# A change to a kernel

A Trainium2 kernel in Tile. Each change is traced through the code before it is run; then its result is given, and at the end why.

## The inputs

From the reference program:

~~~python
D_MODEL = 1024
BATCH = 1
SEQ = 256
DEPTH = 2
N_BRANCH = 4
BRANCH_W = D_MODEL // 4
POOL_WINDOWS = (2, 4, 8, 16)
POOL_GW = BRANCH_W // len(POOL_WINDOWS)
CONV_W = 3
DA_HEADS = 4
DA_HEAD_DIM = BRANCH_W // (2 * DA_HEADS)
DA_V_DIM = 2 * DA_HEAD_DIM
ROPE_THETA = 10000.0
Q_BLOCK = 128
SG_CHUNK = 128
SG_GROUPS = 4
SG_GW = BRANCH_W // SG_GROUPS
N_GROUPS = 4
EXPERTS_PER_GROUP = 4
N_EXPERTS = N_GROUPS * EXPERTS_PER_GROUP
TOP_K = 2
EXPERT_HIDDEN = 256
IN_COLS = BRANCH_W + 3 * BRANCH_W + 3 * BRANCH_W + 2 * BRANCH_W + N_BRANCH * D_MODEL
LN_EPS = 1e-5
NEG_INF = -1e30
DEEPNORM_ALPHA = (2 * DEPTH) ** 0.25
DEEPNORM_BETA = (8 * DEPTH) ** -0.25
kernel_name = 'hybrid_gated_pool_conv_diffattn_sgmlp_hmoe'
_drawn_inputs = setup_inputs
def setup_inputs(seed: int = 0) -> dict:
    key = jax.random.key(seed)
    ks = jax.random.split(key, 32)
    f32 = jnp.float32
    L = DEPTH
    def nrm(k, shape, scale):
        return jax.random.normal(k, shape, f32) * scale
    return {
        'x': nrm(ks[0], (BATCH, SEQ, D_MODEL), 1.0),
        'w_in': nrm(ks[1], (L, D_MODEL, IN_COLS), D_MODEL ** -0.5),
        'pool_w': nrm(ks[2], (L, len(POOL_WINDOWS), POOL_GW, POOL_GW), POOL_GW ** -0.5),
        'pool_scale': 1.0 + nrm(ks[3], (L, BRANCH_W), 0.02),
        'conv_w': nrm(ks[4], (L, CONV_W, BRANCH_W), CONV_W ** -0.5),
        'lam_q1': nrm(ks[5], (L, DA_HEAD_DIM), 0.1),
        'lam_k1': nrm(ks[6], (L, DA_HEAD_DIM), 0.1),
        'lam_q2': nrm(ks[7], (L, DA_HEAD_DIM), 0.1),
        'lam_k2': nrm(ks[8], (L, DA_HEAD_DIM), 0.1),
        'subln_g': 1.0 + nrm(ks[9], (L, DA_V_DIM), 0.02),
        'sg_ln_g': 1.0 + nrm(ks[10], (L, BRANCH_W), 0.02),
        'sg_ln_b': nrm(ks[11], (L, BRANCH_W), 0.02),
        'sg_w': nrm(ks[12], (L, SG_GROUPS, SG_CHUNK, SG_CHUNK), SG_CHUNK ** -0.5),
        'sg_b': 1.0 + nrm(ks[13], (L, SG_GROUPS, SG_CHUNK), 0.02),
        'w_branch': nrm(ks[14], (L, N_BRANCH, BRANCH_W, D_MODEL), BRANCH_W ** -0.5),
        'w_o': nrm(ks[15], (L, D_MODEL, D_MODEL), D_MODEL ** -0.5 * DEEPNORM_BETA),
        'ln1_g': 1.0 + nrm(ks[16], (L, D_MODEL), 0.02),
        'ln1_b': nrm(ks[17], (L, D_MODEL), 0.02),
        'w_rg': nrm(ks[18], (L, D_MODEL, N_GROUPS), D_MODEL ** -0.5),
        'b_rg': nrm(ks[19], (L, N_GROUPS), 0.01),
        'w_re': nrm(ks[20], (L, N_GROUPS, D_MODEL, EXPERTS_PER_GROUP), D_MODEL ** -0.5),
        'b_re': nrm(ks[21], (L, N_GROUPS, EXPERTS_PER_GROUP), 0.01),
        'w_gate': nrm(ks[22], (L, N_EXPERTS, D_MODEL, EXPERT_HIDDEN), D_MODEL ** -0.5),
        'w_up': nrm(ks[23], (L, N_EXPERTS, D_MODEL, EXPERT_HIDDEN), D_MODEL ** -0.5),
        'w_down': nrm(ks[24], (L, N_EXPERTS, EXPERT_HIDDEN, D_MODEL), EXPERT_HIDDEN ** -0.5 * DEEPNORM_BETA),
        'ln2_g': 1.0 + nrm(ks[25], (L, D_MODEL), 0.02),
        'ln2_b': nrm(ks[26], (L, D_MODEL), 0.02),
    }
def setup_inputs(seed=0):
    import zlib
    import numpy as np
    out = dict(_drawn_inputs(seed))
    spreads = {}
    factors = {'pool_scale': 8.0,
     'lam_q1': 3.562,
     'lam_k1': 3.184,
     'lam_q2': 3.397,
     'lam_k2': 6.155,
     'subln_g': 7.321,
     'sg_ln_g': 31.405,
     'sg_ln_b': 29.984,
     'sg_b': 21.436,
     'b_rg': 6.313,
     'b_re': 25.624}
    for name, (base, spread) in spreads.items():
        noise = np.random.default_rng([zlib.crc32(name.encode()), seed]).standard_normal(out[name].shape)
        drawn = base * np.exp(spread * noise) if base else spread * noise
        out[name] = __import__('jax').numpy.asarray(drawn.astype(out[name].dtype))
    for name, factor in factors.items():
        out[name] = (out[name] * factor).astype(out[name].dtype)
    return out
~~~

## The kernel

This version passes the check below. Parts that the changes do not touch are left out, as marked.

~~~python
import math
from contextlib import ExitStack
import numpy as np
import concourse.bass as bass
import concourse.tile as tile
from concourse import mybir
from concourse._compat import with_exitstack
F32 = mybir.dt.float32
F32R = mybir.dt.float32r
BF16 = mybir.dt.bfloat16
I32 = mybir.dt.int32
AF = mybir.ActivationFunctionType
OP = mybir.AluOpType
AX = mybir.AxisListType
L = 2
S = 256
D = 1024
P = 128
KD = D // P
ALPHA = (2 * L) ** 0.25
EPS = 1e-5
NU = 81
SCALE = 32 ** -0.5
RAW = 4
SPL = 8
CAP = 64
NE = 16
AHEAD = RAW + SPL
FIRST_E = 33
C_COS, C_SIN, C_RC, C_IOTA, C_PERM, C_ID, C_REV, C_15 = 0, 256, 512, 1024, 1280, 1408, 1536, 1540
C_N = 1556
W_PS, W_CW, W_SB, W_R, W_WS, W_PW, W_G1, W_B1 = 0, 2, 8, 12, 172, 684, 940, 948
W_N = 956
B_SUB, B_SG, B_SBB, B_R, B_LAM = 0, 256, 512, 768, 788
B_N = 916
def unit_names():
    n = [("p", c) for c in ("u", "vv", "v", "q", "k", "pool", "gb", "gc", "h")]
    for half in range(2):
        for bi, br in enumerate((0, 1, 3, 2)):
            n += [("t", br, half, 0), ("t", br, half, 1)]
            if bi % 2 == 0:
                n.append(("b", br, {0: 1, 3: 2}[br], half))
    n += [("o", kh, half) for kh in range(2) for half in range(2)]
    n += [("g", e, kh) if kh < 2 else ("d", e) for e in range(NE) for kh in range(3)]
    return n
@with_exitstack
def trunk(ctx: ExitStack, tc: tile.TileContext, x, xT, wu, rows, brow, lnp, cst, ut, out):
    nc = tc.nc
    V, A, G, T = nc.vector, nc.scalar, nc.gpsimd, nc.tensor
    dp = ctx.enter_context(tc.tile_pool(name="dp", bufs=1, space=bass.MemoryType.DRAM))
    x2d = dp.tile([P, 2, D], F32, name="x2d")
    cp = ctx.enter_context(tc.tile_pool(name="cp", bufs=1))
    raw_p = ctx.enter_context(tc.tile_pool(name="raw", bufs=RAW))
    sp_p = ctx.enter_context(tc.tile_pool(name="sp", bufs=SPL))
    mp = ctx.enter_context(tc.tile_pool(name="mp", bufs=1))
    big = ctx.enter_context(tc.tile_pool(name="big", bufs=1))
    sm = ctx.enter_context(tc.tile_pool(name="sm", bufs=2))
    ps_mm = ctx.enter_context(tc.tile_pool(name="ps_mm", bufs=3, space=bass.MemoryType.PSUM))
    ps_dn = ctx.enter_context(tc.tile_pool(name="ps_dn", bufs=3, space=bass.MemoryType.PSUM))
    ps_sm = ctx.enter_context(tc.tile_pool(name="ps_sm", bufs=2, space=bass.MemoryType.PSUM))
    uid = [0]
    def nm(s):
        uid[0] += 1
        return f"{s}{uid[0]}"
    def f32(ap):
        return ap.bitcast(F32)
    def split(src, hi, lo):
        A.copy(hi, src)
        V.tensor_tensor(lo, src, f32(hi), op=OP.subtract)
    def psum():
        return ps_mm.tile([P, 512], F32, tag="mm", name=nm("mm"))
    def psum2():
        return [ps_dn.tile([P, 512], F32, tag="dn", name=nm("dn")) for _ in range(2)]
    def psums():
        return ps_sm.tile([P, 512], F32, tag="sm", name=nm("ps"))
    class Unit:
        def __init__(self, l, i, pieces=1, raw=None):
            self.raw = raw if raw is not None else raw_p.tile([P, 2048], F32, tag="raw", name=nm("raw"))
            for q in range(pieces):
                c = slice(q * 2048 // pieces, (q + 1) * 2048 // pieces)
                nc.sync.dma_start(self.raw[:, c], wu[l * NU + i][:, c])
            self.parts = {}
        def half(self, q):
            if q not in self.parts:
                hl = sp_p.tile([P, 2, 1024], F32R, tag="sp", name=nm("sp"))
                hi, lo = hl[:, 0], hl[:, 1]
                split(self.raw[:, q * 1024:(q + 1) * 1024], hi, lo)
                self.parts[q] = (hi, lo)
            return self.parts[q]
        def views(self, q, k):
            w = 1024 // k
            hi, lo = self.half(q)
            return [(hi[:, i * w:(i + 1) * w], lo[:, i * w:(i + 1) * w]) for i in range(k)]
    def load_xT():
        xr = raw_p.tile([P, 2048], F32, tag="raw", name=nm("xr"))
        thi = big.tile([P, KD, S], F32R, tag="thi", name=nm("thi"))
        tlo = big.tile([P, KD, S], F32R, tag="tlo", name=nm("tlo"))
        for q in range(2):
            nc.sync.dma_start(xr[:, q * 1024:(q + 1) * 1024], xT[:, q * 1024:(q + 1) * 1024])
            split(xr[:, q * 1024:(q + 1) * 1024].rearrange("p (k t) -> p k t", t=S),
                  thi[:, q * 4:q * 4 + 4, :], tlo[:, q * 4:q * 4 + 4, :])
        return thi, tlo
# ... lines 103 to 107 left out
    cs = cp.tile([P, C_N], F32, name="cs")
    nc.sync.dma_start(cs, cst)
    utb = cp.tile([P, 2, P], BF16, name="utb")
    nc.sync.dma_start(utb, ut)
    oneb = cp.tile([P, P], BF16, name="oneb")
    G.memset(oneb, 1.0)
    onef = cp.tile([P, P], F32, name="onef")
# ... lines 115 to 118 left out
    iota = cs[:, C_IOTA:C_IOTA + 256]
# ... lines 120 to 123 left out
    identb = cp.tile([P, P], BF16, name="identb")
    G.tensor_copy(identb, ident)
    maskb = utb[:, 1, :]
    def rstd_of(var, n, tag):
        v = sm.tile([P, n], F32, tag=tag + "v", name=nm("v"))
        V.tensor_scalar(v, var, EPS, None, op0=OP.add)
        y = sm.tile([P, n], F32, tag=tag + "y", name=nm("y"))
        V.tensor_scalar(y.bitcast(I32), v.bitcast(I32), -0.5, 1597463007.0, op0=OP.mult, op1=OP.add)
        hv = sm.tile([P, n], F32, tag=tag + "hv", name=nm("hv"))
        V.tensor_scalar(hv, v, -0.5, None, op0=OP.mult)
        for _ in range(3):
            a = sm.tile([P, n], F32, tag=tag + "a", name=nm("a"))
# ... lines 136 to 140 left out
            y2 = sm.tile([P, n], F32, tag=tag + "y2", name=nm("y2"))
            V.scalar_tensor_tensor(y2, a, 1.5, y, op0=OP.add, op1=OP.mult)
            y = y2
        return y
    def three(ps, pairs, first=True, last=True):
        n = len(pairs) * 3
        i = 0
        for ah, al, bh, bl in pairs:
            for a, b in ((ah, bh), (al, bh), (ah, bl)):
                T.matmul(ps, a, b, start=(first and i == 0), stop=(last and i == n - 1))
                i += 1
    def halves(src, dst_of, t, after):
        for q in range(2):
            tp = psums()
            for k in range(4):
                T.transpose(tp[:, k * P:(k + 1) * P], src[:, t, (q * 4 + k) * P:(q * 4 + k + 1) * P], ident)
            after(q, tp.rearrange("p (k c) -> p k c", k=4))
    def stats(src, tag, w):
        st = sm.tile([P, len(src), 6], F32, tag=tag + "st", name=nm("st"))
        for i, s_ in enumerate(src):
            V.bn_stats(st[:, i, :], s_)
        mv = sm.tile([P, 2], F32, tag=tag + "mv", name=nm("mv"))
        V.bn_aggr(mv, st)
        return mv, rstd_of(mv[:, 1:2], 1, tag)
    def manual():
        return tc.manual_schedule(engines={mybir.EngineType.PE, mybir.EngineType.Activation, mybir.EngineType.DVE})
    HS = [slice(0, 512), slice(512, 1024)]
    def load_norm(l, i):
        r = []
        for j in range(2):
            r.append(mp.tile([P, D], F32, tag="gate", bufs=2, name=nm("lnp")))
            nc.sync.dma_start(r[j], lnp[l, i + j].partition_broadcast(P))
        return r
    def residual(x1, t, half, ps):
        V.scalar_tensor_tensor(x1[:, t, HS[half]], x1[:, t, HS[half]], ALPHA, ps, op0=OP.mult, op1=OP.add)
    def tr4(src, t, half):
        tp = psums()
        for k in range(4):
            T.transpose(tp[:, k * P:(k + 1) * P], src[:, t, (half * 4 + k) * P:(half * 4 + k + 1) * P], ident)
        return tp.rearrange("p (k c) -> p k c", k=4)
    def row_to_channels(src, dst, t, half):
        A.copy(dst[:, half * 4:half * 4 + 4, t * P:(t + 1) * P], tr4(src, t, half))
    def row_to_parts(src, hi, lo, t, half):
        d = (slice(None), slice(half * 4, half * 4 + 4), slice(t * P, (t + 1) * P))
        split(tr4(src, t, half), hi[d], lo[d])
    class Norm:
        def __init__(self, st):
            t_ = lambda s_, w=1: sm.tile([P, w], F32, tag="ln" + s_, name=nm("n" + s_))
            self.mv = t_("mv", 2)
            V.bn_aggr(self.mv, st)
            self.v, self.y, self.hv, self.nmu, self.a = t_("v"), t_("y"), t_("hv"), t_("nmu"), t_("a")
            V.tensor_scalar(self.v, self.mv[:, 1:2], EPS, None, op0=OP.add)
            V.tensor_scalar(self.y.bitcast(I32), self.v.bitcast(I32), -0.5, 1597463007.0, op0=OP.mult, op1=OP.add)
            V.tensor_scalar(self.hv, self.v, -0.5, None, op0=OP.mult)
            V.tensor_scalar(self.nmu, self.mv[:, 0:1], -1.0, None, op0=OP.mult)
        def newton(self):
            V.scalar_tensor_tensor(self.a, self.y, self.hv[:, 0:1], self.y, op0=OP.mult, op1=OP.mult)
            V.scalar_tensor_tensor(self.y, self.a, 1.5, self.y, op0=OP.add, op1=OP.mult)
        def all(self):
            for _ in range(3):
                self.newton()
        def norm(self, xs):
            V.tensor_scalar(xs, xs, self.mv[:, 0:1], self.y[:, 0:1], op0=OP.subtract, op1=OP.mult)
        def scale(self, xs, g):
            return V.scalar_tensor_tensor(xs, xs, self.mv[:, 0:1], g, op0=OP.subtract, op1=OP.mult)
        def shift(self, xs, b):
            return V.scalar_tensor_tensor(xs, xs, self.y[:, 0:1], b, op0=OP.mult, op1=OP.add)
    class Router:
        def __init__(self, nrm, sw, lg, t):
            self.nrm, self.sw, self.lg, self.t = nrm, sw, lg, t
        def new(self, s_, shape, dt=F32):
            return sm.tile([P] + shape, dt, tag="r" + s_, name=nm("r" + s_))
        def first(self, s_, src, w):
            m = self.new("m" + s_, [w])
            V.tensor_reduce(m, src, axis=AX.X, op=OP.max)
            yield
            c = self.new("c" + s_, [w, 4])
            V.tensor_tensor(c, src, m[:, :, None].to_broadcast([P, w, 4]), op=OP.is_equal)
            yield
            V.tensor_tensor(c, c, rev[:, None, :].to_broadcast([P, w, 4]), op=OP.mult)
            yield
            r = self.new("r" + s_, [w])
            V.tensor_reduce(r, c, axis=AX.X, op=OP.max)
            yield
            o = self.new("o" + s_, [w, 4])
            V.tensor_tensor(o, c, r[:, :, None].to_broadcast([P, w, 4]), op=OP.is_equal)
            yield
            return m, o
# ... lines 229 to 248 left out
        def slot(self, rk):
            self.s16 = self.new("s16", [16])
            V.scalar_tensor_tensor(self.s16, rk, 1.0, self.sel.rearrange("p g e -> p (g e)"), op0=OP.add, op1=OP.mult)
        def gate(self):
            ngm = self.new("ngm", [1])
# ... lines 254 to 261 left out
            dm = self.new("dm", [1])
            V.tensor_reduce(dm, d, axis=AX.X, op=OP.add)
            ed = self.new("ed", [1])
            A.activation(ed, dm, AF.Exp)
            yield
            dn = self.new("dn", [1])
            V.scalar_tensor_tensor(dn, ed, 1.0, gsum, op0=OP.add, op1=OP.mult)
            g = self.new("g", [4, 4])
            V.scalar_tensor_tensor(g, self.o2, ed[:, 0:1], self.o1, op0=OP.mult, op1=OP.add)
            yield
            V.reciprocal(dn, dn)
            V.tensor_tensor(g, g, self.gsel, op=OP.mult)
            yield
            self.g16 = self.new("g16", [16])
            V.tensor_scalar(self.g16, g.rearrange("p a b -> p (a b)"), dn[:, 0:1], None, op0=OP.mult)
            yield
            self.gh = self.new("gh", [16, 2], F32R)
            V.tensor_copy(self.gh[:, :, 0], self.g16)
            yield
            V.tensor_tensor(self.gh[:, :, 1], self.g16, f32(self.gh[:, :, 0]), op=OP.subtract)
            yield
    def step(gen, n=1):
        for _ in range(n):
            next(gen, None)
    def finish(*gens):
        left = list(gens)
        while left:
            left = [g for g in left if next(g, left) is not left]
    def expert_act(ps, gate, si=None):
        if si is None:
            si = mp.tile([P, 256], F32, tag="yc", bufs=2, name=nm("si"))
        A.activation(si, ps[:, 0:256], AF.Silu)
        V.scalar_tensor_tensor(si, ps[:, 256:512], gate, si, op0=OP.mult, op1=OP.mult)
        return si
    def expert_act_T(si, aT=None):
        tp = psums()[:, :256]
        for j in range(2):
            T.transpose(tp[:, j * P:(j + 1) * P], si[:, j * P:(j + 1) * P], ident)
        if aT is None:
            aT = mp.tile([P, 2, P], F32, tag="aT", bufs=2, name=nm("aT"))
        A.copy(aT, tp.rearrange("p (j q) -> p j q", j=2))
        return aT
    def parts_of(ps, yy=None):
        if yy is None:
            yy = mp.tile([P, 2, 512], F32R, tag="gate", bufs=2, name=nm("yy"))
        split(ps, yy[:, 0], yy[:, 1])
        return yy
    def scatter_mm(q, yy, ps=None, first=True, last=True):
        ps = psum() if ps is None else ps
        for i in range(2):
            T.matmul(ps, q, yy[:, i], start=(first and i == 0), stop=(last and i == 1))
        return ps
    def tail(l, x_in, mhi, mlo, rw, wg, sw, unit, last):
        tks = [slice(0, P), slice(P, 2 * P)]
        x1 = big.tile([P, 2, D], F32, tag="xtok", name=nm("x1"))
        nc.sync.dma_start(x1, x_in)
        gb1 = load_norm(l, 0)
        rT = big.tile([P, KD, S], F32, tag="acc", name=nm("rT"))
        xh = big.tile([P, 2, D], F32R, tag="thi", name=nm("xh"))
        xl = big.tile([P, 2, D], F32R, tag="tlo", name=nm("xl"))
        acc = [[None, None], [None, None]]
        acc[0] = psum2()
        acc[1] = [psum(), psum()]
        wo = {}
        for kh in range(2):
# ... lines 327 to 329 left out
        feed = [(e, j) for p in range(NE // 2 + 1) for e, j in
                ([(2 * p + i, j) for j in range(2) for i in range(2)] if p < NE // 2 else [])
                + ([(2 * p - 2 + i, 2) for i in range(2)] if p else [])]
        at = {f_: i for i, f_ in enumerate(feed)}
        us = []
        limit = [at[12, 0]]
        def look(n):
            while len(us) < min(n, limit[0]):
                i = len(us)
                if i >= len(feed):
                    us.append(Unit(l + 1, i - len(feed)))
                else:
                    r = None if i % AHEAD < RAW else sp_p.tile([P, 2048], F32, tag="sp", name=nm("wr"))
                    us.append(Unit(l, FIRST_E + 3 * feed[i][0] + feed[i][1], raw=r))
        def raw(e, j):
            look(at[e, j] + AHEAD)
            return us[at[e, j]].raw
        look(AHEAD)
        def out_part(t, kh, half):
            three(acc[t][half], [(mhi[:, 4 * kh + k, tks[t]], mlo[:, 4 * kh + k, tks[t]], *wo[kh, half][k]) for k in range(4)],
                  first=(kh == 0), last=(kh == 1))
        def res(t, half, st):
            residual(x1, t, half, acc[t][half])
            V.bn_stats(st[:, half, :], x1[:, t, HS[half]])
        def parts(t, half):
            split(x1[:, t, HS[half]], xh[:, t, HS[half]], xl[:, t, HS[half]])
        def logits(lg, t, ks):
            for k in ks:
                T.matmul(lg, rT[:, k, tks[t]], wg[:, k, 0:20], start=(k == 0), stop=(k == KD - 1))
        Q = [mp.tile([P, NE, CAP], F32R, tag="qk", bufs=2, name=nm("Q")) for _ in range(2)]
        rts = [None, None]
        def rank(t):
            rk = psums()[:, :16]
            if t == 1:
                T.matmul(rk, oneb, rts[0].sel.rearrange("p g e -> p (g e)"), start=True, stop=False)
            T.matmul(rk, utb[:, 0, :], rts[t].sel.rearrange("p g e -> p (g e)"), start=(t == 0), stop=True)
            rts[t].slot(rk)
        def slots(t, e0, n):
            V.tensor_tensor(Q[t][:, e0:e0 + n, :], iota[:, None, :CAP].to_broadcast([P, n, CAP]),
                            rts[t].s16[:, e0:e0 + n, None].to_broadcast([P, n, CAP]), op=OP.is_equal)
        xg = [None, None]
        def gather(c, i):
            if c % 2 == 0 and i == 0:
                xg[c // 2] = mp.tile([P, KD, 512], F32, tag="T16b" if c == 0 else "T16a", name=nm("xg"))
            pg = psum()
            for j in range(2):
                k = 2 * i + j
                n = 0
                for t in range(2):
                    for xx in (xh, xl):
                        T.matmul(pg[:, j * 256:(j + 1) * 256], xx[:, t, k * P:(k + 1) * P],
                                 Q[t][:, 4 * c:4 * c + 4, :].rearrange("p e s -> p (e s)"), start=(n == 0), stop=(n == 3))
                        n += 1
            for j in range(2):
                k = 2 * i + j
                dst, src = xg[c // 2][:, k, (c % 2) * 256:(c % 2 + 1) * 256], pg[:, j * 256:(j + 1) * 256]
                g_, b_ = rw[:, W_G1 + k:W_G1 + k + 1], rw[:, W_B1 + k:W_B1 + k + 1]
                if j == 0:
                    A.activation(dst, src, AF.Identity, bias=b_, scale=g_)
                else:
                    V.tensor_scalar(dst, src, g_, b_, op0=OP.mult, op1=OP.add)
        with manual():
            st = [sm.tile([P, 2, 6], F32, tag=f"lnst{t}", name=nm("st")) for t in range(2)]
# ... lines 393 to 396 left out
            out_part(0, 1, 1)
            row_to_channels(x1, rT, 0, 0)
            res(0, 1, st[0])
            n0 = Norm(st[0])
            out_part(1, 0, 0)
            row_to_channels(x1, rT, 0, 1)
            lg0 = ps_dn.tile([P, 512], F32, tag="dn", name=nm("lg"))[:, :20]
            n0.all()
            n0.norm(x1[:, 0, HS[0]])
            logits(lg0, 0, range(KD))
            r0 = rts[0] = Router(n0, sw, lg0, 0)
            c0 = r0.choose()
            step(c0, 2)
            n0.norm(x1[:, 0, HS[1]])
            out_part(1, 0, 1)
            step(c0, 4)
# ... lines 413 to 419 left out
            slots(0, 0, NE)
            row_to_channels(x1, rT, 1, 0)
            out_part(1, 1, 1)
            lg1 = ps_dn.tile([P, 512], F32, tag="dn", name=nm("lg"))[:, :20]
            logits(lg1, 1, range(4))
            res(1, 1, st[1])
            row_to_channels(x1, rT, 1, 1)
            logits(lg1, 1, range(4, 8))
            n1 = Norm(st[1])
            n1.all()
            r1 = rts[1] = Router(n1, sw, lg1, 1)
            c1 = r1.choose()
            n1.norm(x1[:, 1, HS[0]])
            step(c1, 3)
            n1.norm(x1[:, 1, HS[1]])
            step(c1, 3)
            parts(1, 0)
# ... lines 437 to 440 left out
            slots(1, 0, 4)
            for i in range(4):
                gather(0, i)
            slots(1, 4, NE - 4)
            finish(r0.gate(), r1.gate())
            gs = sm.tile([P, NE // 2], F32, tag="gs", name=nm("gs"))
            key = sm.tile([P, 16], F32, tag="key", name=nm("key"))
            top = sm.tile([P, 8], F32, tag="top", name=nm("top"))
            topi = sm.tile([P, 8], I32, tag="topi", name=nm("topi"))
            def slot_gates():
                gp = psums()[:, :NE * 2].rearrange("p (a b) -> p a b", b=4)
                for p_ in range(NE // 2):
                    for t in range(2):
                        T.matmul(gp[:, p_, :], Q[t][:, 2 * p_:2 * p_ + 2, :].rearrange("p e s -> p (e s)"),
                                 rts[t].gh[:, 2 * p_:2 * p_ + 2, :].rearrange("p a b -> p (a b)"), start=(t == 0), stop=(t == 1))
                for j in range(2):
                    r = slice(j * CAP, (j + 1) * CAP)
                    V.tensor_reduce(gs[r, :], gp[r, :, 2 * j:2 * j + 2], axis=AX.X, op=OP.add)
            def counts():
                cn = psums()[:, :16]
                for t in range(2):
                    T.matmul(cn, oneb, rts[t].sel.rearrange("p g e -> p (g e)"), start=(t == 0), stop=(t == 1))
                V.scalar_tensor_tensor(key, cn, 16.0, down15, op0=OP.mult, op1=OP.add)
                V.max(top, key)
                V.tensor_copy(topi, top)
            def gu(p, kh, ps):
                w = [raw(2 * p + j, kh) for j in range(2)]
                for k in range(4):
                    for j in range(2):
                        c = (p % 4) * P + j * CAP
                        T.matmul(ps[j * CAP:(j + 1) * CAP, :], xg[p // 4][:, 4 * kh + k, c:c + CAP],
                                 w[j][:, k * 512:(k + 1) * 512], start=(kh == 0 and k == 0), stop=(kh == 1 and k == 3))
            def down(p, aT, pd):
                w = [raw(2 * p + j, 2) for j in range(2)]
                for half in range(2):
                    for k in range(2):
                        for j in range(2):
                            c = slice(j * CAP, (j + 1) * CAP)
                            T.matmul(pd[half][c, :], aT[:, k, c], w[j][:, k * 1024 + half * 512:k * 1024 + (half + 1) * 512],
                                     start=(k == 0), stop=(k == 1))
            def slots_T(p):
                tp = psums()[:, :S]
                for t in range(2):
                    T.transpose(tp[:, tks[t]], f32(Q[t][:, 2 * p:2 * p + 2, :].rearrange("p e s -> p (e s)")), ident)
                qt = mp.tile([P, S], F32R, tag="QT", bufs=2, name=nm("QT"))
                A.copy(qt, tp)
                return qt
            def scatter(p, qt, ys, t):
                for half in range(2):
                    mt = moe[:, t, HS[half]]
                    ps = scatter_mm(qt[:, tks[t]], ys[half])
                    if p == 0:
                        V.scalar_tensor_tensor(mt, x1[:, t, HS[half]], ALPHA, ps, op0=OP.mult, op1=OP.add)
                    else:
                        V.tensor_tensor(mt, mt, ps, op=OP.add)
            moe = big.tile([P, 2, D], F32, tag="acc", name=nm("moe"))
            todo = None
            def first_part(p, ps, si):
                if p < NE // 2:
                    ps = psum()
                    gu(p, 0, ps)
                aT = expert_act_T(si) if p else None
                if todo:
                    scatter(*todo, 0)
                if p < NE // 2:
                    gu(p, 1, ps)
                    if p == 0:
                        slot_gates()
                    si = expert_act(ps, gs[:, p:p + 1])
                if todo:
                    scatter(*todo, 1)
                return aT, si
            def second_part(p, aT, yy=None):
                qt = slots_T(p)
                pd = psum2()
                down(p, aT, pd)
                return p, qt, [parts_of(pd[half], None if yy is None else yy[:, half]) for half in range(2)]
            aT, si = first_part(0, None, None)
            counts()
            for t in range(2):
                for half in range(2):
                    xs = x1[:, t, HS[half]]
                    V.tensor_tensor(xs, xs, gb1[0][:, HS[half]], op=OP.mult)
                    V.tensor_tensor(xs, xs, gb1[1][:, HS[half]], op=OP.add)
            more = {0: [(1, 0), (1, 1), (1, 2), (1, 3)], 1: [(2, 0), (2, 1)], 2: [(2, 2), (2, 3)],
                    3: [(3, 0), (3, 1)], 4: [(3, 2), (3, 3)]}
            for p in range(5):
                aT, si = first_part(p + 1, None, si)
                for g in more[p]:
                    gather(*g)
                if p < 4:
                    todo = second_part(p, aT)
                if p == 1:
                    most = nc.values_load(topi[0:1, 0:1], min_val=0, max_val=16 * S + 15)
        overflow(l, rts, key, top, topi, most, x1, moe)
        limit[0] = len(feed) + (0 if last else 2)
        with manual():
            todo = second_part(4, aT)
            for p in (5, 6):
                aT, si = first_part(p + 1, None, si)
                if p == 6 and not last:
                    look(limit[0])
                    for q in range(2):
                        us[len(feed)].half(q)
                todo = second_part(p, aT)
            gb2 = mp.tile([P, 2, D], F32, tag="T16a", name=nm("lnp"))
            nc.sync.dma_start(gb2, lnp[l, 2:4].partition_broadcast(P))
            aT = expert_act_T(si)
            fin = {}
            qt = slots_T(7)
            for half in range(2):
                fin[0, half] = scatter_mm(todo[1][:, tks[0]], todo[2][half], last=False)
            pd = psum2()
            down(7, aT, pd)
            if not last:
                for q in range(2):
                    us[len(feed) + 1].half(q)
            yy = mp.tile([P, 2, 2, 512], F32R, tag="T16b", name=nm("yy"))
            ys = [parts_of(pd[half], yy[:, half]) for half in range(2)]
            for half in range(2):
                fin[1, half] = scatter_mm(todo[1][:, tks[1]], todo[2][half], psum() if half == 0 else psums(), last=False)
            for t in range(2):
                for half in range(2):
                    scatter_mm(qt[:, tks[t]], ys[half], fin[t, half], first=False)
            if not last:
                nhi = big.tile([P, KD, S], F32R, tag="thi", name=nm("nhi"))
                nlo = big.tile([P, KD, S], F32R, tag="tlo", name=nm("nlo"))
            st = [sm.tile([P, 2, 6], F32, tag=f"lnst{t}", name=nm("st")) for t in range(2)]
            def add(t, half):
                mt = moe[:, t, HS[half]]
                V.tensor_tensor(mt, mt, fin[t, half], op=OP.add)
                V.bn_stats(st[t][:, half, :], mt)
            def done(t, half):
                if last:
                    nc.sync.dma_start(out[t * P:(t + 1) * P, HS[half]], moe[:, t, HS[half]])
                else:
                    row_to_parts(moe, nhi, nlo, t, half)
            def norm2(t):
                n_ = Norm(st[t])
                n_.newton()
                n_.scale(moe[:, t, HS[0]], gb2[:, 0, HS[0]])
                n_.newton()
                n_.scale(moe[:, t, HS[1]], gb2[:, 0, HS[1]])
                n_.newton()
                for half in range(2):
                    n_.shift(moe[:, t, HS[half]], gb2[:, 1, HS[half]])
            add(0, 0)
            add(0, 1)
            norm2(0)
            for half in range(2):
                add(1, half)
                done(0, half)
            norm2(1)
            for half in range(2):
                done(1, half)
            if not last:
                nc.sync.dma_start(x2d, moe)
        return None if last else (x2d, nhi, nlo, us[len(feed):])
    def overflow(l, rts, key, top, topi, k0, x1, moe):
        tks = [slice(0, P), slice(P, 2 * P)]
        def chunk(i, base, n):
            en = sm.tile([P, 1], I32, tag="en", name=nm("en"))
            V.tensor_scalar(en, topi[:, i:i + 1], 15, None, op0=OP.bitwise_and)
            V.tensor_scalar(en, en, -3, 45 + l * NU + FIRST_E, op0=OP.mult, op1=OP.add)
            eu = nc.values_load(en[0:1, 0:1], engines=(mybir.EngineType.SP,), min_val=l * NU + FIRST_E,
                                max_val=l * NU + FIRST_E + 45)
            ww = mp.tile([P, 4096], F32, tag="T16b", name=nm("ow"))
            wd = big.tile([P, 2048], F32, tag="thi", name=nm("od"))
            for j, w in enumerate((ww[:, 0:2048], ww[:, 2048:4096], wd)):
                nc.sync.dma_start(w, wu[bass.ds(eu + j, 1)].rearrange("a p c -> p (a c)"))
            oo = big.tile([P, 2048], F32, tag="tlo", name=nm("oo"))
            xs = oo[:, 0:1024].rearrange("p (k s) -> p k s", k=KD)
            si = oo[:, 1024:1280]
            aT = oo[:, 1280:1536].rearrange("p (j s) -> p j s", j=2)
            oh = sm.tile([P, 16], F32, tag="oh", name=nm("oh"))
            V.tensor_scalar(oh, key, top[:, i:i + 1], None, op0=OP.is_equal)
            q, gt = [], []
            for t in range(2):
                sg = sm.tile([P, 2], F32, tag="osg", name=nm("osg"))
                for j, v in enumerate((rts[t].s16, rts[t].g16)):
                    m = sm.tile([P, 16], F32, tag="om", name=nm("om"))
                    V.tensor_tensor(m, v, oh, op=OP.mult)
                    V.tensor_reduce(sg[:, j:j + 1], m, axis=AX.X, op=OP.add)
                q_ = oo[:, 1536 + t * P:1536 + (t + 1) * P]
                if n < P:
                    V.memset(q_, 0.0)
                V.tensor_scalar(q_[:, :n], iota[:, base:base + n], sg[:, 0:1], None, op0=OP.is_equal)
                q.append(q_)
                gt.append(sg[:, 1:2])
            for k0 in (0, 4):
                pg = psum().rearrange("p (k s) -> p k s", k=4)
                for k in range(4):
                    for t in range(2):
                        T.matmul(pg[:, k, :], x1[:, t, (k0 + k) * P:(k0 + k + 1) * P], q[t], start=(t == 0), stop=(t == 1))
                A.copy(xs[:, k0:k0 + 4, :], pg)
            gp = psums()[:, :1]
            for t in range(2):
                T.matmul(gp, q[t], gt[t], start=(t == 0), stop=(t == 1))
            g_ = sm.tile([P, 1], F32, tag="og", name=nm("og"))
            V.tensor_copy(g_, gp)
            tp = psums()[:, :S]
            for t in range(2):
                T.transpose(tp[:, tks[t]], q[t], ident)
            qt = mp.tile([P, S], F32R, tag="QT", bufs=2, name=nm("QT"))
            A.copy(qt, tp)
            ps = psum()
            for k in range(KD):
                T.matmul(ps, xs[:, k, :], ww[:, k * 512:(k + 1) * 512], start=(k == 0), stop=(k == KD - 1))
            expert_act_T(expert_act(ps, g_[:, 0:1], si), aT)
            pd = psum2()
            for half in range(2):
                for k in range(2):
                    T.matmul(pd[half], aT[:, k, :], wd[:, k * 1024 + half * 512:k * 1024 + (half + 1) * 512],
                             start=(k == 0), stop=(k == 1))
            ys = [parts_of(pd[half]) for half in range(2)]
            for t in range(2):
                for half in range(2):
                    mt = moe[:, t, HS[half]]
                    V.tensor_tensor(mt, mt, scatter_mm(qt[:, tks[t]], ys[half]), op=OP.add)
        def past(base, n, i, most):
            k_ = nc.values_load(topi[0:1, i:i + 1], min_val=0, max_val=16 * S + 15) if i else k0
            with tc.If(k_ > 16 * base + 15):
                chunk(i, base, n)
                if base == CAP and i == 0:
                    past(CAP + P, CAP, 0, 2)
                if i + 1 < most:
                    past(base, n, i + 1, most)
        past(CAP, P, 0, 7)
    def layer(l, x_in, thi, tlo, last, early):
        nxt_u = [0]
        def unit():
            i = nxt_u[0]
            nxt_u[0] += 1
            if i < len(early):
                return early[i]
            return Unit(l, i)
        lam_init = 0.8 - 0.6 * math.exp(-0.3 * l)
        tks = [slice(0, P), slice(P, 2 * P)]
        merged = big.tile([P, 2, D], F32, tag="acc", name=nm("acc"))
        mhi = mlo = None
        if True:
            us = [unit() for _ in range(2)]
            rw = big.tile([P, W_N], F32, tag="rw", name=nm("rw"))
            nc.sync.dma_start(rw, rows[l])
            bc = big.tile([P, B_N], F32, tag="bc", name=nm("bc"))
            nc.sync.dma_start(bc, brow[l].partition_broadcast(P))
            misc = big.tile([P, 2048], F32, tag="xtok", name=nm("misc"))
# ... lines 688 to 690 left out
            for t in range(2):
                for i in range(2):
                    ps = psum()[:, :256]
                    for q in range(2):
                        three(ps, [(thi[:, 4 * q + k, tks[t]], tlo[:, 4 * q + k, tks[t]], *w) for k, w in enumerate(us[i].views(q, 4))],
                              first=(q == 0), last=(q == 1))
                    A.activation(uv[:, t, i * 256:(i + 1) * 256], ps, AF.Gelu_apprx_tanh)
            u = unit()
            pv = [psum()[:, :256] for _ in range(2)]
            for q in range(2):
                for t in range(2):
                    three(pv[t], [(thi[:, 4 * q + k, tks[t]], tlo[:, 4 * q + k, tks[t]], *w) for k, w in enumerate(u.views(q, 4))],
                          first=(q == 0), last=(q == 1))
            for t in range(2):
                A.copy(vt[:, t, :], pv[t])
            wr = rw[:, W_R:W_R + 160].rearrange("p (k c) -> p k c", k=KD)
            wg = big.tile([P, KD, 40], F32, tag="wg", name=nm("wg"))
            V.tensor_tensor(wg[:, :, 0:20], wr, rw[:, W_G1:W_G1 + 8, None].to_broadcast([P, KD, 20]), op=OP.mult)
            V.tensor_tensor(wg[:, :, 20:40], wr, rw[:, W_B1:W_B1 + 8, None].to_broadcast([P, KD, 20]), op=OP.mult)
            wsum = sm.tile([P, 40], F32, tag="wsum", name=nm("wsum"))
            V.tensor_reduce(wsum, wg.rearrange("p k c -> p c k"), axis=AX.X, op=OP.add)
            pw = psums()[:, :40]
            T.matmul(pw, onef, wsum, start=True, stop=True)
            sw = sm.tile([P, 40], F32, tag="sw", name=nm("sw"))
            V.tensor_copy(sw[:, 0:20], pw[:, 0:20])
            V.tensor_tensor(sw[:, 20:40], pw[:, 20:40], bc[:, B_R:B_R + 20], op=OP.add)
            def proj_ch():
                u = unit()
                res = [psum()[:, :S] for _ in range(2)]
                for q in range(2):
                    for j in range(2):
                        c = slice(j * P, (j + 1) * P)
                        three(res[j], [(w[0][:, c], w[1][:, c], thi[:, 4 * q + k, :], tlo[:, 4 * q + k, :])
                                       for k, w in enumerate(u.views(q, 4))], first=(q == 0), last=(q == 1))
                return res
            yhl = mp.tile([P, 2, 4, 2, S], F32R, tag="T16b", name=nm("yhl"))
            yh = [yhl[:, 0, b_] for b_ in range(4)]
            yl = [yhl[:, 1, b_] for b_ in range(4)]
            scr = mp.tile([P, 2 * 1024 + 4 * 272 * 2], F32, tag="T16a", name=nm("scr"))
            sc_n = [0]
            ct_n = [0]
            def ct():
                i = ct_n[0] % 4
                ct_n[0] += 1
                return scr[:, 2048 + i * 544:2048 + (i + 1) * 544].rearrange("p (j t) -> p j t", j=2)
            rot = []
            for name in ("q", "k"):
                res = proj_ch()
                src = mp.tile([P, 2, S], F32, tag="qk", bufs=2, name=nm("qk"))
                for j in range(2):
                    A.copy(src[:, j, :], res[j])
                for j in range(2):
                    pp = psums()[:, :S]
                    T.matmul(pp, perm, src[:, j, :], start=True, stop=True)
                    tmp = misc[:, 1792:2048]
                    V.tensor_tensor(tmp, pp, sin, op=OP.mult)
                    V.tensor_tensor(src[:, j, :], src[:, j, :], cos, op=OP.mult)
                    V.tensor_tensor(src[:, j, :], src[:, j, :], tmp, op=OP.add)
                rot.append(src)
            qr, kr = rot
            pr = sm.tile([P, 2, 32], F32, tag="lam", name=nm("pr"))
# ... lines 752 to 754 left out
            ls = sm.tile([P, 2], F32, tag="ls", name=nm("ls"))
            V.tensor_reduce(ls, pr, axis=AX.X, op=OP.add)
            le = sm.tile([P, 2], F32, tag="le", name=nm("le"))
            A.activation(le, ls, AF.Exp)
            lam = sm.tile([P, 1], F32, tag="lm", name=nm("lm"))
# ... lines 760 to 762 left out
            for t in range(2):
                nk = (t + 1) * P
                po = psums()[:, :256]
                for hp in range(2):
                    ss = [b.rearrange("p (h k) -> p h k", h=2)[:, :, :nk] for b in psum2()]
# ... lines 768 to 773 left out
                    mx = sm.tile([P, 2, 2], F32, tag="mx", name=nm("mx"))
# ... lines 775 to 780 left out
                    den = sm.tile([P, 2, 2], F32, tag="den", name=nm("den"))
# ... lines 782 to 795 left out
                    aT = mp.tile([P, 2, 256], F32, tag="aT", bufs=2, name=nm("aT"))[:, :, :nk]
# ... lines 797 to 802 left out
                sq = mp.tile([P, 256], F32, tag="yc", bufs=2, name=nm("sq"))
                A.activation(sq, po, AF.Square, scale=0.125)
                ssum = sm.tile([P, 4], F32, tag="ssum", name=nm("ssum"))
                V.tensor_reduce(ssum, sq.rearrange("p (h e) -> p h e", h=4), axis=AX.X, op=OP.add)
                rs = rstd_of(ssum, 4, "rms")
                yc = mp.tile([P, 256], F32, tag="yc", bufs=2, name=nm("yc"))
# ... lines 809 to 815 left out
            PADW = 16
# ... lines 817 to 868 left out
            for t in range(2):
                vv = uv[:, t, 256:]
                mv, rs = stats([vv], "sgl", 256)
                vn = mp.tile([P, 256], F32, tag="yc", bufs=2, name=nm("vn"))
# ... lines 873 to 875 left out
                yd = mp.tile([P, 256], F32, tag="yc", bufs=2, name=nm("yd"))
# ... lines 877 to 887 left out
            for half in range(2):
                wb = None
                for bi, br in enumerate((0, 1, 3, 2)):
                    g_ = mp.tile([P, 2, 512], F32, tag="gate", bufs=2, name=nm("gate"))
# ... lines 892 to 911 left out
                if half == 0:
                    mhl = mp.tile([P, 2, KD, S], F32R, tag="T16a", name=nm("mhl"))
# ... lines 914 to 921 left out
    xt, (thi, tlo) = x, first
# ... lines 923 to 926 left out
def constants():
    c = np.zeros((P, C_N), np.float32)
    half = 16
# ... lines 930 to 932 left out
    si = np.sin(ang.astype(np.float64)).astype(np.float32).T
    c[:, C_COS:C_COS + 256] = np.tile(co, (8, 1))
    c[:, C_SIN:C_SIN + 256] = np.tile(np.concatenate([-si, si], 0), (4, 1))
# ... lines 936 to 955 left out
COLS = {"pool": 0, "gb": 256, "gc": 512, "h": 768, "q": 1024, "k": 1280, "v": 1536, "u": 1792, "vv": 2048}
def kernel(**inputs):
    import concourse.bacc as bacc
    from concourse.bass_utils import run_bass_kernel_spmd
    I = {k: np.asarray(v) for k, v in inputs.items()}
    f = np.float32
    def kt(w):
        k = w.shape[0] // P
        return w.reshape(k, P, w.shape[1]).transpose(1, 0, 2).reshape(P, 2048)
# ... lines 965 to 988 left out
    for l in range(L):
# ... lines 990 to 1000 left out
        brow[l, B_SUB:B_SUB + 256] = np.tile(I["subln_g"][l], 4)
# ... lines 1002 to 1018 left out
    for name, a in arrs.items():
        a = np.ascontiguousarray(a)
        arrays[f"in_{name}_dram"] = a
        args.append(nc.dram_tensor(f"in_{name}_dram", a.shape, mybir.dt.from_np(a.dtype), kind="ExternalInput").ap())
    args.append(nc.dram_tensor("out_0_dram", (S, D), F32, kind="ExternalOutput").ap())
# ... lines 1024 to 1028 left out
~~~

## The check

Each version is built for the chip and then run in the instruction-level simulator with its race detector on. The run must end, and the outputs must be finite and agree with the reference within bounds. A version can fail by a data race, a semaphore race, a deadlock, NaN or inf, wrong values, a read of memory that it has not written, or a refusal by the build. The simulator fills memory that was never written with NaN and refuses most reads of bytes that still belong to an earlier tile. Tile gives a tile its slot at its first write; tiles of one tag take their slots in the order in which the code first writes them, while other ready work may be reordered; a deadlock over slots is found when the kernel is built.

## Change 1, to the kernel above

~~~diff
--- before.py
+++ after.py
@@ -293,8 +293,8 @@
         A.activation(si, ps[:, 0:256], AF.Silu)
         V.scalar_tensor_tensor(si, ps[:, 256:512], gate, si, op0=OP.mult, op1=OP.mult)
         return si
-    def expert_act_T(si, aT=None):
-        tp = psums()[:, :256]
+    def expert_act_T(si, aT=None, tp=None):
+        tp = (psums() if tp is None else tp)[:, :256]
         for j in range(2):
             T.transpose(tp[:, j * P:(j + 1) * P], si[:, j * P:(j + 1) * P], ident)
         if aT is None:
@@ -447,6 +447,7 @@
             key = sm.tile([P, 16], F32, tag="key", name=nm("key"))
             top = sm.tile([P, 8], F32, tag="top", name=nm("top"))
             topi = sm.tile([P, 8], I32, tag="topi", name=nm("topi"))
+            ei = sm.tile([P, 8], I32, tag="ei", name=nm("ei"))
             def slot_gates():
                 gp = psums()[:, :NE * 2].rearrange("p (a b) -> p a b", b=4)
                 for p_ in range(NE // 2):
@@ -463,6 +464,25 @@
                 V.scalar_tensor_tensor(key, cn, 16.0, down15, op0=OP.mult, op1=OP.add)
                 V.max(top, key)
                 V.tensor_copy(topi, top)
+                V.tensor_scalar(ei, topi, 15, None, op0=OP.bitwise_and)
+                V.tensor_scalar(ei, ei, -3, 45 + l * NU + FIRST_E, op0=OP.mult, op1=OP.add)
+            def spare(i, base, n, tag, q):
+                oh = sm.tile([P, 16], F32, tag="oh", name=nm("oh"))
+                V.tensor_scalar(oh, key, top[:, i:i + 1], None, op0=OP.is_equal)
+                gt = []
+                for t in range(2):
+                    sg = sm.tile([P, 2], F32, tag=tag + "sg", name=nm("osg"))
+                    for j, v in enumerate((rts[t].s16, rts[t].g16)):
+                        m = sm.tile([P, 16], F32, tag="om", name=nm("om"))
+                        V.tensor_tensor(m, v, oh, op=OP.mult)
+                        V.tensor_reduce(sg[:, j:j + 1], m, axis=AX.X, op=OP.add)
+                    if n < P:
+                        V.memset(q[t], 0.0)
+                    V.tensor_scalar(q[t][:, :n], iota[:, base:base + n], sg[:, 0:1], None, op0=OP.is_equal)
+                    gt.append(sg[:, 1:2])
+                eu = nc.values_load(ei[0:1, i:i + 1], engines=(mybir.EngineType.SP,), min_val=l * NU + FIRST_E,
+                                    max_val=l * NU + FIRST_E + 45)
+                return eu, gt
             def gu(p, kh, ps):
                 w = [raw(2 * p + j, kh) for j in range(2)]
                 for k in range(4):
@@ -523,16 +543,19 @@
                     V.tensor_tensor(xs, xs, gb1[0][:, HS[half]], op=OP.mult)
                     V.tensor_tensor(xs, xs, gb1[1][:, HS[half]], op=OP.add)
             more = {0: [(1, 0), (1, 1), (1, 2), (1, 3)], 1: [(2, 0), (2, 1)], 2: [(2, 2), (2, 3)],
-                    3: [(3, 0), (3, 1)], 4: [(3, 2), (3, 3)]}
+                    3: [(3, 0), (3, 1), (3, 2), (3, 3)]}
             for p in range(5):
                 aT, si = first_part(p + 1, None, si)
-                for g in more[p]:
-                    gather(*g)
                 if p < 4:
+                    for g in more[p]:
+                        gather(*g)
                     todo = second_part(p, aT)
                 if p == 1:
                     most = nc.values_load(topi[0:1, 0:1], min_val=0, max_val=16 * S + 15)
-        overflow(l, rts, key, top, topi, most, x1, moe)
+                if p == 3:
+                    fq = [sm.tile([P, P], F32, tag="fq", name=nm("fq")) for _ in range(2)]
+                    fullest = spare(0, CAP, P, "f", fq)
+        overflow(l, rts, topi, most, spare, fullest, fq, x1, moe)
         limit[0] = len(feed) + (0 if last else 2)
         with manual():
             todo = second_part(4, aT)
@@ -596,58 +619,42 @@
             if not last:
                 nc.sync.dma_start(x2d, moe)
         return None if last else (x2d, nhi, nlo, us[len(feed):])
-    def overflow(l, rts, key, top, topi, k0, x1, moe):
+    def overflow(l, rts, topi, k0, spare, fullest, fq, x1, moe):
         tks = [slice(0, P), slice(P, 2 * P)]
-        def chunk(i, base, n):
-            en = sm.tile([P, 1], I32, tag="en", name=nm("en"))
-            V.tensor_scalar(en, topi[:, i:i + 1], 15, None, op0=OP.bitwise_and)
-            V.tensor_scalar(en, en, -3, 45 + l * NU + FIRST_E, op0=OP.mult, op1=OP.add)
-            eu = nc.values_load(en[0:1, 0:1], engines=(mybir.EngineType.SP,), min_val=l * NU + FIRST_E,
-                                max_val=l * NU + FIRST_E + 45)
+        def bank():
+            return ps_dn.tile([P, 512], F32, tag="dn", name=nm("od"))
+        def chunk(i, base, n, picked):
+            oo = big.tile([P, 1792], F32, tag="tlo", name=nm("oo"))
+            q = fq if picked else [oo[:, 1536 + t * P:1536 + (t + 1) * P] for t in range(2)]
+            eu, gt = picked or spare(i, base, n, "o", q)
             ww = mp.tile([P, 4096], F32, tag="T16b", name=nm("ow"))
             wd = big.tile([P, 2048], F32, tag="thi", name=nm("od"))
             for j, w in enumerate((ww[:, 0:2048], ww[:, 2048:4096], wd)):
                 nc.sync.dma_start(w, wu[bass.ds(eu + j, 1)].rearrange("a p c -> p (a c)"))
-            oo = big.tile([P, 2048], F32, tag="tlo", name=nm("oo"))
             xs = oo[:, 0:1024].rearrange("p (k s) -> p k s", k=KD)
             si = oo[:, 1024:1280]
             aT = oo[:, 1280:1536].rearrange("p (j s) -> p j s", j=2)
-            oh = sm.tile([P, 16], F32, tag="oh", name=nm("oh"))
-            V.tensor_scalar(oh, key, top[:, i:i + 1], None, op0=OP.is_equal)
-            q, gt = [], []
-            for t in range(2):
-                sg = sm.tile([P, 2], F32, tag="osg", name=nm("osg"))
-                for j, v in enumerate((rts[t].s16, rts[t].g16)):
-                    m = sm.tile([P, 16], F32, tag="om", name=nm("om"))
-                    V.tensor_tensor(m, v, oh, op=OP.mult)
-                    V.tensor_reduce(sg[:, j:j + 1], m, axis=AX.X, op=OP.add)
-                q_ = oo[:, 1536 + t * P:1536 + (t + 1) * P]
-                if n < P:
-                    V.memset(q_, 0.0)
-                V.tensor_scalar(q_[:, :n], iota[:, base:base + n], sg[:, 0:1], None, op0=OP.is_equal)
-                q.append(q_)
-                gt.append(sg[:, 1:2])
             for k0 in (0, 4):
-                pg = psum().rearrange("p (k s) -> p k s", k=4)
+                pg = bank().rearrange("p (k s) -> p k s", k=4)
                 for k in range(4):
                     for t in range(2):
                         T.matmul(pg[:, k, :], x1[:, t, (k0 + k) * P:(k0 + k + 1) * P], q[t], start=(t == 0), stop=(t == 1))
                 A.copy(xs[:, k0:k0 + 4, :], pg)
-            gp = psums()[:, :1]
+            gp = bank()[:, :1]
             for t in range(2):
                 T.matmul(gp, q[t], gt[t], start=(t == 0), stop=(t == 1))
             g_ = sm.tile([P, 1], F32, tag="og", name=nm("og"))
             V.tensor_copy(g_, gp)
-            tp = psums()[:, :S]
+            tp = bank()[:, :S]
             for t in range(2):
                 T.transpose(tp[:, tks[t]], q[t], ident)
             qt = mp.tile([P, S], F32R, tag="QT", bufs=2, name=nm("QT"))
             A.copy(qt, tp)
-            ps = psum()
+            ps = bank()
             for k in range(KD):
                 T.matmul(ps, xs[:, k, :], ww[:, k * 512:(k + 1) * 512], start=(k == 0), stop=(k == KD - 1))
-            expert_act_T(expert_act(ps, g_[:, 0:1], si), aT)
-            pd = psum2()
+            expert_act_T(expert_act(ps, g_[:, 0:1], si), aT, bank())
+            pd = [bank(), bank()]
             for half in range(2):
                 for k in range(2):
                     T.matmul(pd[half], aT[:, k, :], wd[:, k * 1024 + half * 512:k * 1024 + (half + 1) * 512],
@@ -656,11 +663,11 @@
             for t in range(2):
                 for half in range(2):
                     mt = moe[:, t, HS[half]]
-                    V.tensor_tensor(mt, mt, scatter_mm(qt[:, tks[t]], ys[half]), op=OP.add)
+                    V.tensor_tensor(mt, mt, scatter_mm(qt[:, tks[t]], ys[half], bank()), op=OP.add)
         def past(base, n, i, most):
-            k_ = nc.values_load(topi[0:1, i:i + 1], min_val=0, max_val=16 * S + 15) if i else k0
+            k_ = nc.values_load(topi[0:1, i:i + 1], min_val=0, max_val=16 * S + 15) if i or base > CAP else k0
             with tc.If(k_ > 16 * base + 15):
-                chunk(i, base, n)
+                chunk(i, base, n, fullest if base == CAP and i == 0 else None)
                 if base == CAP and i == 0:
                     past(CAP + P, CAP, 0, 2)
                 if i + 1 < most:
~~~

### Trace

1. The diff, hunk by hunk.
 - `expert_act_T` gains `tp=None`; only the transpose bank's source changes.
 - A new tile `ei` [P,8] I32 in `sm`.
 - `counts` adds two DVE operations writing `ei`. A new function `spare` uses tags `oh`, `tag+"sg"`, `om`, writes `q[t]`, and loads `eu` on SP.
 - `more`: gathers (3,2),(3,3) move from p=4 to p=3. At p=3 two `fq` tiles [P,128] F32 appear and `spare(0, CAP, P, "f", fq)` runs inside `manual()`.
 - `overflow` takes `spare, fullest, fq`. `chunk` uses `bank()` (tag `dn`, 3 slots) for every PSUM tile, and `oo` shrinks to 1792 columns.
 - `past` reloads `topi` when `base > CAP`, and passes `fullest` only for `base == CAP and i == 0`.

2. Does `tp` reach the transposes correctly? `(psums() if tp is None else tp)[:, :256]` gives a 256-column slice either way. The call `expert_act_T(expert_act(ps, g_[:, 0:1], si), aT, bank())` binds `aT` and then `tp`. Two 128-column transposes into one 2 KiB bank use half of it. This closes.

3. Are the values in `ei` right, and written before they are read? `V.tensor_copy(topi, top)` fills all 8 columns on all partitions; `bitwise_and` 15 leaves 15-e if `down15` holds what its name says (its definition is left out). Then -3·(15-e)+45+l·81+33 = 3e+33+81l. For e=0 in layer 0 this is 33; for e=15 it is 78, equal to the stated `max_val` 33+45. The arithmetic matches the removed `en` lines, widened from one column to eight, and all values are far below 2^24. `past` reaches i=6 (`most=7`), inside 8 columns. The load now runs for i=0 even without overflow, and the low four bits bound it in every case.

4. Does `spare` read anything not yet made? `key` and `top` come from `counts()`, called after `first_part(0)`. `rts[t].s16` was made by `slot(rk)`, and `g16` by `finish(r0.gate(), r1.gate())`, before the pair loop. All precede p=3. For `fq`, n=128=P, so no memset is needed: `tensor_scalar(q[t][:, :n], iota[:, 64:192], ...)` writes all 128 columns. For a later chunk with base 192, n=64, the memset covers the whole 128 before columns 0..63 are written, and `iota[:, 192:256]` ends exactly at the 256-column table. Every byte of `q` is written before `T.matmul` and `T.transpose` read it.

5. Do the `sm` slots (two each) run out inside the in-order region? Per call: `oh` once, `fsg` twice, `om` four times, `fq` twice. The first two `om` tiles fill both slots; the third waits for the reduce of the first, an earlier DVE instruction. Both `fsg` tiles stay alive to the overflow block through `gt`; nothing else takes tag `fsg` until layer 1, after that block. Later chunks use `osg`, so they do not claim the held slots. `fq` behaves likewise: two tiles, two slots. No wait points forwards.

6. Can the SP load block the unit DMAs that PE needs? `values_load(ei[0:1, 0:1], engines=SP)` waits for the DVE write made in `counts()` near p=0, not for the p=3 work, since `ei` is its only tile. Unit DMAs needed by that DVE work were issued earlier in program order. No cycle appears.

7. Do the moved gathers find their data and slots? `gather(2,0)` at p=1 creates `xg[1]` (T16a). At p=3, `gather(3,0..3)` write columns 256:512 for k=0..7, i taking pairs of k. The first reader of those columns is `gu(6)` (c = 2·128 = 256), after the overflow. Each gather takes one `mm` bank, drained by one ACT and one DVE instruction; with three banks the fourth waits for the first's drains, earlier in both orders. `first_part(4)` has its bank read by `expert_act` before the gathers. `xh` and `xl` now have their last reads at p=3, so `wd` (tag `thi`) and `oo` (tag `tlo`) become available earlier than before, never while still read.

8. Is anything of pair 4 or 5 in the slots the chunk takes? `todo` from `second_part(3)` is consumed by both `scatter` calls in `first_part(5)`, so `gate` and `QT` are free. T16b holds `xg[0]`, whose last reader is `gu(3)`. `aT` (pair 4) and `si` (pair 5) live in tags `aT` and `yc`; the chunk's `si` and `aT` are slices of `oo`. No conflict.

9. Three `dn` banks per chunk: is that enough? Sequence: pg, pg, gp, tp, ps, transpose bank, pd0, pd1, then four scatter banks. Pg0, pg1, gp fill three; tp takes pg0's after `A.copy`; ps takes pg1's; the transpose bank takes gp's after the copy to `g_`. Pd0 and pd1 take those of tp and ps, both read by then. At the scatters, pd0 and pd1 may be held while the third bank is free, and the second scatter waits for `parts_of(pd[0])`, which needs no scatter. At most two must coexist. On entry the last `dn` users are `second_part(3)`'s pd tiles, drained by `parts_of`; on exit `second_part(4)` asks for two. `scatter_mm(..., bank())` starts with first=True, so it overwrites, and accumulates only the hi/lo pair. The Trainium skill says one first matmul clears bits over the bank's quadrants; in pg each 128-column group finishes its pair before the next opens, so no open group is damaged.

10. Does the shrunken `oo` hold its slices? xs 0:1024, si 1024:1280, aT 1280:1536, q 1536:1792 for t=0,1. The end is exactly 1792. In the picked case the q area is never written and never read.

11. Registers and control: `eu` is loaded on SP before the block and used in it only by `nc.sync.dma_start`, also SP. `past(CAP + P, CAP, 0, 2)` now reloads `topi[0:1, 0:1]`, the same value as `k0`, on all engines. For i=0, base 192 `fullest` is not passed, since base differs from CAP. Correct pairing.

12. Space: printed tiles give cp 7,760, raw and sp 98,304, mp 55,808 and big 41,536, i.e. 203,408 bytes (the Trainium skill gives about 208 KiB usable). The `sm` total cannot be formed because `choose` and other parts are left out. Growth is 1,024 for `fq` plus roughly a hundred for `ei` and `fsg`, less `en`. A refusal cannot be excluded, but no printed line shows it.

13. Weighing: the riskiest new access is the chunk's read of `fq`, `gt` and `eu` produced outside the conditional. It is closed by the full-width write `q[t][:, :n]` with n=P and by the dedicated tags `fq` and `fsg`. The remaining doubt is the thin space margin. The forecast is a pass.

Verdict before the run: it passes the check (chance of passing: 84 in 100).

### Result

The version passed the check.

## Why change 1 passed

A near version deadlocked:

~~~text
DeadlockException: Deadlock detected!
Tile osg500_2838 (needed by I-2835, BassTileConditionalBlock from kernel.py::669) is waiting for a slot of tag 'osg' of pool 'sm' (bufs=2); all of that tag's slots are held by osg464_2671, osg468_2680.
If the tiles on a line above must be live at the same time, raise bufs= for their tag or give some of them another tag.
  line 1031, in kernel: with tile.TileContext(nc, schedule_with_timeline_sim=True) as tc:
~~~

From that version to this one:

~~~diff
--- before.py
+++ after.py
@@ -467,23 +467,21 @@
                 V.tensor_scalar(ei, topi, 15, None, op0=OP.bitwise_and)
                 V.tensor_scalar(ei, ei, -3, 45 + l * NU + FIRST_E, op0=OP.mult, op1=OP.add)
-            def spare(i, base, n):
+            def spare(i, base, n, tag, q):
                 oh = sm.tile([P, 16], F32, tag="oh", name=nm("oh"))
                 V.tensor_scalar(oh, key, top[:, i:i + 1], None, op0=OP.is_equal)
-                q, gt = [], []
+                gt = []
                 for t in range(2):
-                    sg = sm.tile([P, 2], F32, tag="osg", name=nm("osg"))
+                    sg = sm.tile([P, 2], F32, tag=tag + "sg", name=nm("osg"))
                     for j, v in enumerate((rts[t].s16, rts[t].g16)):
                         m = sm.tile([P, 16], F32, tag="om", name=nm("om"))
                         V.tensor_tensor(m, v, oh, op=OP.mult)
                         V.tensor_reduce(sg[:, j:j + 1], m, axis=AX.X, op=OP.add)
-                    q_ = sm.tile([P, P], F32, tag="oq", name=nm("oq"))
                     if n < P:
-                        V.memset(q_, 0.0)
-                    V.tensor_scalar(q_[:, :n], iota[:, base:base + n], sg[:, 0:1], None, op0=OP.is_equal)
-                    q.append(q_)
+                        V.memset(q[t], 0.0)
+                    V.tensor_scalar(q[t][:, :n], iota[:, base:base + n], sg[:, 0:1], None, op0=OP.is_equal)
                     gt.append(sg[:, 1:2])
                 eu = nc.values_load(ei[0:1, i:i + 1], engines=(mybir.EngineType.SP,), min_val=l * NU + FIRST_E,
                                     max_val=l * NU + FIRST_E + 45)
-                return eu, q, gt
+                return eu, gt
             def gu(p, kh, ps):
                 w = [raw(2 * p + j, kh) for j in range(2)]
@@ -556,6 +554,7 @@
                     most = nc.values_load(topi[0:1, 0:1], min_val=0, max_val=16 * S + 15)
                 if p == 3:
-                    fullest = spare(0, CAP, P)
-        overflow(l, rts, topi, most, spare, fullest, x1, moe)
+                    fq = [sm.tile([P, P], F32, tag="fq", name=nm("fq")) for _ in range(2)]
+                    fullest = spare(0, CAP, P, "f", fq)
+        overflow(l, rts, topi, most, spare, fullest, fq, x1, moe)
         limit[0] = len(feed) + (0 if last else 2)
         with manual():
@@ -621,15 +620,16 @@
                 nc.sync.dma_start(x2d, moe)
         return None if last else (x2d, nhi, nlo, us[len(feed):])
-    def overflow(l, rts, topi, k0, spare, fullest, x1, moe):
+    def overflow(l, rts, topi, k0, spare, fullest, fq, x1, moe):
         tks = [slice(0, P), slice(P, 2 * P)]
         def bank():
             return ps_dn.tile([P, 512], F32, tag="dn", name=nm("od"))
         def chunk(i, base, n, picked):
-            eu, q, gt = picked or spare(i, base, n)
+            oo = big.tile([P, 1792], F32, tag="tlo", name=nm("oo"))
+            q = fq if picked else [oo[:, 1536 + t * P:1536 + (t + 1) * P] for t in range(2)]
+            eu, gt = picked or spare(i, base, n, "o", q)
             ww = mp.tile([P, 4096], F32, tag="T16b", name=nm("ow"))
             wd = big.tile([P, 2048], F32, tag="thi", name=nm("od"))
             for j, w in enumerate((ww[:, 0:2048], ww[:, 2048:4096], wd)):
                 nc.sync.dma_start(w, wu[bass.ds(eu + j, 1)].rearrange("a p c -> p (a c)"))
-            oo = big.tile([P, 1536], F32, tag="tlo", name=nm("oo"))
             xs = oo[:, 0:1024].rearrange("p (k s) -> p k s", k=KD)
             si = oo[:, 1024:1280]
~~~

The riskiest point is what `fullest` carries into `overflow`. `spare(0, CAP, P, "f", fq)` runs before the conditional. Its two `sg` tiles stay live through `gt`, which the chunk reads at `T.matmul(gp, q[t], gt[t], ...)`. A Tile conditional block is scheduled as one unit, so those two tiles are not released until the block ends. The other chunks inside the block still call `spare` and need two `sg` tiles of their own.

In the near version both calls wrote `tag="osg"`. Pool `sm` has `bufs=2`. The message says `osg500_2838`, needed by the `BassTileConditionalBlock`, waits while `osg464_2671` and `osg468_2680` hold every slot; these two are likely the `fullest` pair. That conditional lies inside the one whose chunk reads `gt`, and it waits for a slot that only the end of the enclosing one can free.

The passing line is `tag=tag + "sg"`: `fsg` outside, `osg` inside. The second carried value is protected the same way. `q` was tag `oq` for both callers; now it is `fq` outside and slices of `oo` inside. That `oq` would also have deadlocked is likely, not run. `oh` and `om` remain shared, but their last readers are inside `spare`, so the outer ones are released before the block.

The rule comes from the message, with the code giving the lifetimes.

On a chip. No chip run of this version is shown, and a pass in the simulator leaves that open.

The trace in hindsight. Step 5 decided it: "Both `fsg` tiles stay alive to the overflow block through `gt`" and "Later chunks use `osg`, so they do not claim the held slots", with the same said of `fq`. That is the separation the near version lacked. The trace did not say that the block is scheduled as one unit. Step 12 has a false figure: the printed tags of `mp` are `gate` 8,192, `yc` 2,048, `aT` 4,096 (its larger tile is `[P, 2, 256]`), `qk` 8,192, `T16b` 16,384, `T16a` 16,896 and `QT` 2,048, together 57,856 bytes and not 55,808. Recounted, 7,760 + 98,304 + 57,856 + 41,536 = 205,456 bytes, which leaves about 7,400 of about 212,800 for `sm` and the parts left out. `oo` ends at 1792, and the `dn` chain fits three banks. Step 3 took `down15` by its name, and step 12 left the `sm` total open; the pass settles the space doubt for this build.

To carry over. When work is hoisted out of a Tile conditional whose other branches call the same helper, check for each tile it carries into the block that the calls inside use another tag (the message's other cure is to raise `bufs=`).
